# A change to a kernel

A Trainium2 kernel in Tile. Each change is traced through the code before it is run; then its result is given, and at the end why.

## The inputs

From the reference program:

~~~python
D_MODEL = 1024
BATCH = 1
SEQ = 1024
DEPTH = 1
MEM_TOKENS = 256
EPS = 1e-6
GLA_HEADS = 4
GLA_DK = 64
GLA_DV = 128
GLA_GATE_RANK = 16
GLA_GATE_NORM = 16.0
GLA_CHUNK = 64
MLA_HEADS = 8
MLA_Q_RANK = 256
MLA_KV_RANK = 128
MLA_NOPE = 64
MLA_ROPE = 32
MLA_QK = MLA_NOPE + MLA_ROPE
MLA_V = 64
ROPE_THETA = 10000.0
Q_BLOCK = 128
XA_HEADS = 4
XA_HEAD_DIM = 128
D_FF = 2816
CONV_W = 3
GLA_QK_W = GLA_HEADS * GLA_DK
GLA_V_W = GLA_HEADS * GLA_DV
MLA_OUT_W = MLA_HEADS * MLA_V
MIX_WIDTH = GLA_V_W + MLA_OUT_W
IN_SPLITS = (GLA_QK_W, GLA_QK_W, GLA_V_W, GLA_GATE_RANK, GLA_V_W, MLA_Q_RANK, MLA_KV_RANK, MLA_ROPE)
IN_WIDTH = int(sum(IN_SPLITS))
IN_SPLIT_POINTS = tuple(int(p) for p in np.cumsum(IN_SPLITS)[:-1])
kernel_name = "hymba_gla_mla_memxattn_convffn"
~~~

The reference program's inputs, by name, type and shape:

~~~text
x: float32 [1, 1024, 1024]
mem: float32 [1, 256, 1024]
positions: int32 [1, 1024]
norm_mix: float32 [1, 1024]
w_in: float32 [1, 1024, 1968]
gla_gate_w2: float32 [1, 16, 256]
gla_gate_b: float32 [1, 256]
gla_out_norm: float32 [1, 128]
mla_q_a_norm: float32 [1, 256]
mla_w_uq: float32 [1, 256, 768]
mla_kv_a_norm: float32 [1, 128]
mla_w_ukv: float32 [1, 128, 1024]
mla_q_norm: float32 [1, 96]
mla_k_norm: float32 [1, 96]
w_out: float32 [1, 1024, 1024]
norm_xa: float32 [1, 1024]
norm_mem: float32 [1, 1024]
xa_w_q: float32 [1, 1024, 512]
xa_w_kv: float32 [1, 1024, 1024]
xa_q_norm: float32 [1, 128]
xa_k_norm: float32 [1, 128]
xa_w_o: float32 [1, 512, 1024]
norm_ffn: float32 [1, 1024]
ffn_w_gate: float32 [1, 1024, 2816]
ffn_w_up: float32 [1, 1024, 2816]
ffn_conv_w: float32 [1, 3, 2816]
ffn_conv_b: float32 [1, 2816]
ffn_w_down: float32 [1, 2816, 1024]
~~~

## The kernel

This version passes the check below. Parts that the changes do not touch are left out, as marked.

~~~python
from contextlib import ExitStack
import numpy as np
import concourse.bacc as bacc
import concourse.bass as bass
import concourse.tile as tile
from concourse import mybir
from concourse.bass_utils import run_bass_kernel_spmd
from concourse.masks import make_identity
F32 = mybir.dt.float32
F32R = mybir.dt.float32r
BF16 = mybir.dt.bfloat16
I32 = mybir.dt.int32
# ... lines 13 to 15 left out
AX = mybir.AxisListType
P = 128
S = 1024
D = 1024
NB = S // P
KD = D // P
EPS = 1e-6
GH, GDK, GDV, GRANK = 4, 64, 128, 16
MH, MQR, MKVR, NOPE, ROPE, MQK, MV = 8, 256, 128, 64, 32, 96, 64
XH, XD, MEM = 4, 128, 256
F = 2816
NF = F // P
C_Q, C_K, C_V, C_A, C_OG, C_CQ, C_CKV, C_PE, C_END = 0, 256, 512, 1024, 1040, 1552, 1808, 1936, 1968
NEG = -1.0e30
def build(tc, a, out, dbg=None):
    nc = tc.nc
    dbg = dbg or (lambda *_: None)
    es = ExitStack()
    PSUM = bass.MemoryType.PSUM
    const = es.enter_context(tc.tile_pool(name="const", bufs=1))
    big = es.enter_context(tc.tile_pool(name="big", bufs=8))
    def psum(name):
        return tc.tile_pool(name=name, bufs=1, space=PSUM, reuse_waits="tile")
    def pool(name, side=None):
        return tc.tile_pool(name=name, bufs=1, reuse_waits="tile", **({"side": side} if side else {}))
    def k16(shape, dt, name):
        return big.tile(shape, dt, name=name, tag="k16", bufs=8)
    mm = nc.tensor.matmul
    def act(o, i, f, **kw):
        nc.scalar.activation(out=o, in_=i, func=f, **kw)
    def tt(o, x, y, op, eng=None):
        (eng or nc.vector).tensor_tensor(out=o, in0=x, in1=y, op=op)
    def stt(o, x, s, y, op0, op1):
        nc.vector.scalar_tensor_tensor(out=o, in0=x, scalar=s, in1=y, op0=op0, op1=op1)
    def f32(ap):
        return ap.bitcast(F32)
    def split(hi, lo, src, gain=None):
        if gain is None:
            act(hi, src, AF.Copy)
            tt(lo, src, f32(hi), ALU.subtract)
        else:
            act(hi, src, AF.Copy, scale=gain)
            stt(lo, src, gain, f32(hi), ALU.mult, ALU.subtract)
    def mm3(o, pairs, last=True):
        n = len(pairs)
        for i, (lh, ll, rh, rl) in enumerate(pairs):
            mm(o, lhsT=ll, rhs=rh, start=i == 0, stop=False)
            mm(o, lhsT=lh, rhs=rl, start=False, stop=False)
            mm(o, lhsT=lh, rhs=rh, start=False, stop=last and i == n - 1)
    ident = const.tile([P, P], F32, name="ident")
    make_identity(nc, ident)
    identb = const.tile([P, P], BF16, name="identb")
    nc.vector.tensor_copy(out=identb, in_=ident)
    maskb = const.tile([P, P], BF16, name="maskb")
    nc.gpsimd.memset(maskb, 0.0)
    nc.gpsimd.affine_select(out=maskb, in_=maskb, pattern=[[-1, P]], compare_op=ALU.is_ge,
                            fill=NEG, base=0, channel_multiplier=1)
    mask8 = const.tile([P, P], mybir.dt.int8, name="mask8")
    nc.gpsimd.memset(mask8, 1.0)
    nc.gpsimd.affine_select(out=mask8, in_=mask8, pattern=[[1, P]], compare_op=ALU.is_ge,
                            fill=0.0, base=0, channel_multiplier=-1)
    umat = const.tile([P, P], F32, name="umat")
# ... lines 78 to 81 left out
    R_CW, R_CB, R_XQ, R_XK, R_MQ, R_MK, R_NM, R_NX, R_MEM = 0, 66, 88, 89, 90, 91, 92, 100, 108
    cols = const.tile([P, P], F32, name="cols")
    def rows_load():
        rows = p1c.tile([P, P], F32, name="rows")
        nc.vector.memset(rows, 0.0)
        ld = nc.scalar.dma_start
        ld(out=rows[R_NM:R_NM + 8, :], in_=a["norm_mix"].rearrange("o (r c) -> (o r) c", c=P))
        ld(out=rows[R_CW:R_CW + 66, :], in_=a["ffn_conv_w"].rearrange("o w (r c) -> (o w r) c", c=P))
        ld(out=rows[R_CB:R_CB + 22, :], in_=a["ffn_conv_b"].rearrange("o (r c) -> (o r) c", c=P))
        ld(out=rows[R_XQ:R_XQ + 1, :], in_=a["xa_q_norm"])
        ld(out=rows[R_XK:R_XK + 1, :], in_=a["xa_k_norm"])
        ld(out=rows[R_MQ:R_MQ + 1, 0:NOPE], in_=a["mla_q_norm"][:, 0:NOPE])
# ... lines 94 to 100 stand in the diff
    def col(r):
        return cols[:, r:r + 1]
    alr = const.tile([P, NB, GRANK + 1], F32, name="alr")
    sspe = const.tile([P, NB], F32, name="sspe")
    xsrow = const.tile([P, NB, XH], F32, name="xsrow")
    nc.vector.memset(alr[:, :, GRANK:GRANK + 1], 1.0)
    smp = es.enter_context(tc.tile_pool(name="smp", bufs=1))
    def small(shape, name, bufs=3):
        return smp.tile(shape, F32, name=name, tag=name, bufs=bufs)
    def rsqrt(dst, ssq, n, inv, post=None, nm="rs"):
        ms = small([P, 8], nm + "_m", 2)[:, 0:n]
        nc.vector.tensor_scalar(out=ms, in0=ssq, scalar1=inv, scalar2=EPS, op0=ALU.mult, op1=ALU.add)
# ... lines 113 to 115 left out
        nc.vector.tensor_scalar(out=yi, in0=yi, scalar1=-1, scalar2=0x5F3759DF, op0=ALU.mult, op1=ALU.add)
        tq = small([P, 8], nm + "_t", 2)[:, 0:n]
        for i in range(3):
            tt(tq, yy, yy, ALU.mult)
            stt(tq, tq, -0.5, ms, ALU.mult, ALU.mult)
            stt(dst if (i == 2 and post is None) else yy, tq, 1.5, yy, ALU.add, ALU.mult)
        if post is not None:
            nc.vector.tensor_scalar(out=dst, in0=yy, scalar1=post, scalar2=None, op0=ALU.mult)
    epsc = const.tile([P, 1], F32, name="epsc")
    nc.vector.memset(epsc, EPS)
    def rsqrt_act(dst, ssq, n, inv, post=None, nm="ra"):
        yy = small([P, 8], nm + "_y", 2)[:, 0:n]
        act(yy, ssq, AF.Ln, scale=inv, bias=epsc)
        act(yy, yy, AF.Exp, scale=-0.5)
        ms = small([P, 8], nm + "_m", 2)[:, 0:n]
        nc.vector.tensor_scalar(out=ms, in0=ssq, scalar1=inv, scalar2=EPS, op0=ALU.mult, op1=ALU.add)
        tq = small([P, 8], nm + "_t", 2)[:, 0:n]
        tt(tq, yy, yy, ALU.mult)
        stt(tq, tq, -0.5, ms, ALU.mult, ALU.mult)
        stt(yy if post else dst, tq, 1.5, yy, ALU.add, ALU.mult)
        if post is not None:
            nc.vector.tensor_scalar(out=dst, in0=yy, scalar1=post, scalar2=None, op0=ALU.mult)
    def load_piece(pl, dram, r0, c0, n, name, gain=None, kts=2, rb=2, wb=10):
        raw = pl.tile([P, kts, n], F32, name=f"raw_{name}", tag="raw", bufs=rb)
        nc.sync.dma_start(out=raw, in_=dram[r0:r0 + kts * P, c0:c0 + n].rearrange("(k p) n -> p k n", p=P))
        hi = pl.tile([P, kts, n], F32R, name=f"hi_{name}", tag="w", bufs=wb)
        lo = pl.tile([P, kts, n], F32R, name=f"lo_{name}", tag="w", bufs=wb)
        if gain is None:
            split(hi, lo, raw)
        else:
            for j in range(kts):
                split(hi[:, j], lo[:, j], raw[:, j], col(gain + r0 // P + j))
        return hi, lo
    def load_chunk(pl, dram, c0, n, nk, name, gain=None):
        ps = [load_piece(pl, dram, 2 * P * i, c0, n, f"{name}{i}", gain) for i in range(nk // 2)]
        return [(ps[k // 2][0][:, k % 2], ps[k // 2][1][:, k % 2]) for k in range(nk)]
    def transpose_block(srcs, hi, lo, tp):
        for k, s_ in enumerate(srcs):
            nc.tensor.transpose(tp[:, k, :], s_, ident)
        split(hi, lo, tp)
    def xblk(lst, t):
        return lst[t // 4][:, :, (t % 4) * P:(t % 4 + 1) * P]
    def norm_transpose(src, hi, lo, pl, tp, gain=None, tag="hn", nb=2):
        xn = pl.tile([P, D], F32, name="xn", tag=tag, bufs=nb)
        ss = small([P, 1], "nss")
        act(xn, src, AF.Square, accum_out=ss)
        r = small([P, 1], "nr")
        rsqrt_act(r, ss, 1, 1.0 / D)
        if gain is None:
            nc.vector.tensor_scalar(out=xn, in0=src, scalar1=r, scalar2=None, op0=ALU.mult)
# ... lines 166 to 197 stand in the diff
        r = small([P, 1], "nr")
# ... lines 199 to 209 stand in the diff
    rt1 = p1c.tile([P, 6, NB, 16], F32, name="rt1", tag="raw", bufs=2)
    ktab = p1c.tile([P, 4, NB, 16], F32, name="ktab")
    ang, kq, kh, sn, cs, rtmp = [rt1[:, i] for i in range(6)]
    posi = const.tile([P, NB], I32, name="posi")
    nc.scalar.dma_start(out=posi, in_=a["positions"].rearrange("o (t p) -> p (o t)", p=P))
    posf = const.tile([P, NB], F32, name="posf")
    nc.vector.tensor_copy(out=posf, in_=posi)
    inv = const.tile([P, 16], F32, name="inv")
# ... lines 218 to 220 left out
    tt(ang, posf.unsqueeze(2).broadcast_to(shp), inv.unsqueeze(1).broadcast_to(shp), ALU.mult)
    MAGIC = 12582912.0
    nc.vector.tensor_scalar(out=kq, in0=ang, scalar1=float(np.float32(1 / (2 * np.pi))), scalar2=MAGIC,
                            op0=ALU.mult, op1=ALU.add)
    nc.vector.tensor_scalar(out=kq, in0=kq, scalar1=MAGIC, scalar2=None, op0=ALU.subtract)
    nc.vector.tensor_scalar(out=kh, in0=kq, scalar1=MAGIC * 2048, scalar2=None, op0=ALU.add)
# ... lines 227 to 229 left out
    for i in range(4):
        q = 2.0 ** (np.floor(np.log2(rem)) - 11)
        v = np.floor(rem / q) * q if i < 3 else float(np.float32(rem))
        pieces.append(float(v))
        rem -= v
    for i, c in enumerate(pieces):
        stt(ang, kh, -c, ang, ALU.mult, ALU.add)
        stt(ang, kq, -c, ang, ALU.mult, ALU.add)
    PI = float(np.nextafter(np.float32(np.pi), np.float32(0)))
    nc.vector.tensor_scalar(out=ang, in0=ang, scalar1=PI, scalar2=-PI, op0=ALU.min, op1=ALU.max)
    act(sn, ang, AF.Sin)
    act(ang, ang, AF.Abs)
    nc.vector.tensor_scalar(out=ang, in0=ang, scalar1=-1.0, scalar2=float(np.float32(np.pi / 2)),
# ... lines 243 to 271 stand in the diff
        for m_ in range(2):
            for hf in range(2):
                o = pj(512)
                mm3(o, [(W[k][0][:, m_ * P:(m_ + 1) * P], W[k][1][:, m_ * P:(m_ + 1) * P], xh[hf][:, k], xl[hf][:, k])
# ... lines 276 to 281 stand in the diff
    nc.sync.dma_start(out=w2[GRANK:GRANK + 1, :], in_=a["gla_gate_b"])
    qbd = g.tile([P, 2, 2, 2, P], F32, name="qbd")
    attb = [g.tile([P, GH, P], F32, name=f"attb{i}") for i in range(1)]
    st = [g.tile([P, 2, 256], F32, name=f"st{i}") for i in range(2)]
    for z in [qbd] + attb + st:
        nc.gpsimd.memset(z, 0.0)
    def gla(pr):
        tok = slice(pr * 256, (pr + 1) * 256)
        def gt(name, shape=[P, 2, 256], bufs=1):
            return g.tile(shape, F32, name=name, tag=name, bufs=bufs)
        ap_ = gl([GRANK + 1, 2, P], "alrp")
        for b in range(2):
# ... lines 294 to 299 stand in the diff
        la = gt("la")
        act(la, z, AF.Abs)
# ... lines 302 to 307 stand in the diff
                mm(cp[:, hp, b * P:(b + 1) * P], lhsT=la[:, b, hp * P:(hp + 1) * P], rhs=umat, start=True, stop=True)
        cum, e1, e2, e3 = gt("cum"), gt("e1"), gt("e2"), gt("e3")
        nc.vector.tensor_copy(out=cum, in_=cp)
        act(e1, cp, AF.Exp)
        act(e2, cp, AF.Exp, scale=-1.0)
        cv = cum.rearrange("p h (c i) -> p (h c) i", i=64)
        tt(e3.rearrange("p h (c i) -> p (h c) i", i=64), cv[:, :, 63:64].broadcast_to([P, 8, 64]), cv, ALU.subtract)
        act(e3, e3, AF.Exp)
        dec = small([P, 2, 2, 2], "dec", 2)
        nc.vector.tensor_copy(out=dec, in_=e1.rearrange("p h (b c i) -> p h b c i", c=2, i=64)[:, :, :, :, 63])
        d128 = small([P, 2, 2, 1], "d128", 2)
        tt(d128, dec[:, :, :, 0:1], dec[:, :, :, 1:2], ALU.mult)
        e1v = e1.rearrange("p h (b i) -> p h b i", b=2)
        for par in range(2):
            r = slice(64 * par, 64 * par + 64)
            tt(qbd[r, :, :, par], e1v[r], qkT[r, 0:2, tok].rearrange("p h (b i) -> p h b i", b=2), ALU.mult)
        tt(e1, e1, qkT[:, 0:2, tok], ALU.mult)
        tt(e2, e2, qkT[:, 2:4, tok], ALU.mult)
        tt(e3, e3, qkT[:, 2:4, tok], ALU.mult)
        tt(e1v[:, :, :, 64:128], e1v[:, :, :, 64:128], dec[:, :, :, 0:1].broadcast_to([P, 2, 2, 64]), ALU.mult)
        ke2 = cum.rearrange("p h (b i) -> p h b i", b=2)
        e3v = e3.rearrange("p h (b i) -> p h b i", b=2)
# ... lines 330 to 361 stand in the diff
                       start=True, stop=True)
                for par in range(2):
                    r = slice(64 * par, 64 * par + 64)
                    c = slice(128 * par, 128 * par + 128)
                    for hp in range(2):
                        if t == 0:
# ... lines 368 to 373 stand in the diff
            nc.vector.tensor_reduce(out=ss, in_=osq, axis=AX.X, op=ALU.add)
            r = small([P, GH], "gr", 2)
# ... lines 376 to 387 stand in the diff
        nc.vector.tensor_reduce(out=ss[:, 0:1], in_=sq[:, 0:256], axis=AX.X, op=ALU.add)
        nc.vector.tensor_reduce(out=ss[:, 1:2], in_=sq[:, 256:384], axis=AX.X, op=ALU.add)
        nc.vector.tensor_reduce(out=sspe[:, t:t + 1], in_=sq[:, 384:416], axis=AX.X, op=ALU.add)
        nc.vector.tensor_scalar(out=ss[:, 1:2], in0=ss[:, 1:2], scalar1=2.0, scalar2=None, op0=ALU.mult)
        r = small([P, 2], "cr")
        rsqrt(r, ss, 2, 1.0 / MQR)
        act(kpe[:, t], o[:, 384:416], AF.Copy)
        stt(ctm[:, t, 0:256], o[:, 0:256], r[:, 0:1], cgain[:, 0:256], ALU.mult, ALU.mult)
        stt(ctm[:, t, 256:384], o[:, 256:384], r[:, 1:2], cgain[:, 256:384], ALU.mult, ALU.mult)
        rtm = small([P, 16], "rtm", 2)
        tt(krot[:, t, 0:16], kpe[:, t, 0:16], ktab[:, 0, t], ALU.mult)
        tt(rtm, kpe[:, t, 16:32], ktab[:, 1, t], ALU.mult)
        tt(krot[:, t, 0:16], krot[:, t, 0:16], rtm, ALU.subtract)
        tt(krot[:, t, 16:32], kpe[:, t, 16:32], ktab[:, 2, t], ALU.mult)
# ... lines 402 to 452 stand in the diff
        nc.vector.tensor_reduce(out=ss[:, 4:8], in_=sq[:, :, 0:NOPE], axis=AX.X, op=ALU.add)
        nc.vector.tensor_scalar(out=ss[:, 4:8], in0=ss[:, 4:8], scalar1=sspe[:, t:t + 1], scalar2=None, op0=ALU.add)
        sq = m.tile([P, 4, MQK], F32, name="msq", tag="msq", bufs=1)
        tt(sq, qn, qn, ALU.mult, nc.gpsimd)
# ... lines 457 to 463 stand in the diff
        tt(kn[:, :, NOPE:], krot[:, t].unsqueeze(1).broadcast_to([P, 4, ROPE]), rk.broadcast_to([P, 4, ROPE]), ALU.mult)
        rt = m.tile([P, 2, 4, 16], F32, name="rt", tag="rt", bufs=1)
        x1, x2 = qn[:, :, 64:80], qn[:, :, 80:96]
        def tb(i):
            return tab[:, i, t].unsqueeze(1).broadcast_to([P, 4, 16])
        pe_ = nc.gpsimd
        tt(rt[:, 0], x2, tb(1), ALU.mult, pe_)
        tt(rt[:, 1], x1, tb(3), ALU.mult, pe_)
        tt(x1, x1, tb(0), ALU.mult, pe_)
# ... lines 473 to 536 stand in the diff
        KTl = k16([MQK, 4, S], F32R, f"KTl{gi}")
# ... lines 538 to 566 stand in the diff
    qps = psum("qps"); qpc = qps.__enter__()
    def tp3():
        return qpc.tile([P, KD, P], F32, name="tp", tag="tp", bufs=2)
    def pj3(shape=[P, 512], name="pj", bufs=3):
        return qpc.tile(shape, F32, name=name, tag=name, bufs=bufs)
    oh, ol, hh = [], [], []
    for hf in range(2):
        oh.append(k16([P, KD, 512], F32R, f"oh{hf}"))
        ol.append(k16([P, KD, 512], F32R, f"ol{hf}"))
        for t in range(4 * hf, 4 * hf + 4):
            srcs = [og[:, t, k * P:(k + 1) * P] for k in range(4)]
            srcs += [VO[i][:, t, k * P:(k + 1) * P] for i in range(2) for k in range(2)]
            transpose_block(srcs, xblk(oh, t), xblk(ol, t), tp3())
    for hf in range(2):
        hh.append(k16([P, 4, D], F32, f"hh{hf}"))
        nc.sync.dma_start(out=hh[hf], in_=a["x"][hf * 512:(hf + 1) * 512, :].rearrange("(t p) n -> p t n", p=P))
    h_ = [hh[t // 4][:, t % 4] for t in range(NB)]
    for n in range(2):
        W = load_chunk(p3c, a["w_out"], n * 512, 512, KD, f"wo{n}")
        for t in range(NB):
            o = pj3()
            mm3(o, [(xblk(oh, t)[:, k], xblk(ol, t)[:, k], W[k][0], W[k][1]) for k in range(KD)])
            hs = h_[t][:, n * 512:(n + 1) * 512]
            tt(hs, hs, o, ALU.add)
# ... lines 591 to 593 left out
    def hn_half(hf):
        hnh[hf] = k16([P, KD, 512], F32R, f"hnh{hf}")
        hnl[hf] = k16([P, KD, 512], F32R, f"hnl{hf}")
        for t in range(4 * hf, 4 * hf + 4):
            norm_transpose(h_[t], xblk(hnh, t), xblk(hnl, t), p3c, tp3())
    def heads_norm(o, post, dst):
        xs = p3c.tile([P, XH, XD], F32, name="xs", tag="xs", bufs=2)
        act(xs, o.rearrange("p (h d) -> p h d", h=XH), AF.Copy)
        xsq = p3c.tile([P, XH, XD], F32, name="xsq", tag="xsq", bufs=1)
        act(xsq, xs, AF.Square)
        ss = small([P, XH], "xss", 2)
        nc.vector.tensor_reduce(out=ss, in_=xsq, axis=AX.X, op=ALU.add)
        rsqrt_act(dst, ss, XH, 1.0 / XD, post=post)
        return xs
    hn_half(0)
    xk16 = k16([P, 2, XH, MEM], F32R, "xk16")
    mn = k16([P, 2, KD, MEM], F32R, "mn")
# ... lines 611 to 614 left out
    for n in range(2):
        W = load_chunk(p3c, a["xa_w_kv"], n * 512, 512, KD, f"xkv{n}", R_MEM)
        for b in range(2):
            bs = slice(b * P, (b + 1) * P)
            o = pj3()
            mm3(o, [(mn[:, 0, k, bs], mn[:, 1, k, bs], W[k][0], W[k][1]) for k in range(KD)])
            if n == 1:
                nc.vector.tensor_copy(out=xv[:, b], in_=o)
                continue
            r = small([P, XH], "xr", 2)
            xs = heads_norm(o, None, r)
            tt(xs, xs, r.unsqueeze(2).broadcast_to([P, XH, XD]), ALU.mult)
            tp = pj3([P, XH, P], "xt", 1)
            for h in range(XH):
                nc.tensor.transpose(tp[:, h], xs[:, h], ident)
            split(xk16[:, 0, :, bs], xk16[:, 1, :, bs], tp, col(R_XK))
    QX = []
    W = load_chunk(p3c, a["xa_w_q"], 0, 512, KD, "xq", R_NX)
    for hf in range(2):
        if hf:
            hn_half(1)
        qx = k16([P, 2, XH, 512], F32R, f"qx{hf}")
        QX.append(qx)
        for t in range(4 * hf, 4 * hf + 4):
            ts_ = slice((t % 4) * P, (t % 4 + 1) * P)
            o = pj3()
            mm3(o, [(xblk(hnh, t)[:, k], xblk(hnl, t)[:, k], W[k][0], W[k][1]) for k in range(KD)])
            xs = heads_norm(o, float(XD ** -0.5), xsrow[:, t])
            tp = pj3([P, XH, P], "xt", 1)
            for h in range(XH):
                nc.tensor.transpose(tp[:, h], xs[:, h], ident)
            split(qx[:, 0, :, ts_], qx[:, 1, :, ts_], tp, col(R_XQ))
    qps.__exit__(None, None, None)
    p3.__exit__(None, None, None)
    p4 = pool("p4"); p4c = p4.__enter__()
    aps = psum("aps"); apc = aps.__enter__()
    def pa(shape, name, tag, bufs):
        return apc.tile(shape, F32, name=name, tag=tag, bufs=bufs)
# ... lines 653 to 657 left out
    def xa_scores(t):
        hf, ts_ = t // 4, slice((t % 4) * P, (t % 4 + 1) * P)
        s_ = pa([P, XH, MEM], "XS", "XS", 1)
        for h in range(XH):
            mm3(s_[:, h], [(QX[hf][:, 0, h, ts_], QX[hf][:, 1, h, ts_], xk16[:, 0, h], xk16[:, 1, h])])
        mx = small([P, XH], "xmx", 2)
        nc.vector.tensor_reduce(out=mx, in_=s_, axis=AX.X, op=ALU.max, negate=True)
        tt(mx, mx, xsrow[:, t], ALU.mult)
        p = p4c.tile([P, XH, MEM], F32, name="xp", tag="xp", bufs=2)
        rs = small([P, XH], "xrs", 2)
        for h in range(XH):
            act(p[:, h], s_[:, h], AF.Exp, scale=xsrow[:, t, h:h + 1], bias=mx[:, h:h + 1], accum_out=rs[:, h:h + 1])
        ri = small([P, XH], "xri", 2)
        nc.vector.reciprocal(out=ri, in_=rs)
        tt(p, p, ri.unsqueeze(2).broadcast_to([P, XH, MEM]), ALU.mult)
        return p
    def xa_out(t, p):
        hf = t // 4
        op_ = pa([P, XH, P], "XO", "XO", 1)
        for hh_ in range(2):
            tp = pa([P, 2, 2, P], "XPT", "XPT", 1)
            for h in range(2):
                for b in range(2):
                    nc.tensor.transpose(tp[:, h, b], p[:, 2 * hh_ + h, b * P:(b + 1) * P], ident)
            pT = p4c.tile([P, 2, 2, P], F32, name="xpT", tag="xpT", bufs=2)
            if hh_:
                act(pT, tp, AF.Copy)
            else:
                nc.vector.tensor_copy(out=pT, in_=tp)
            for h in range(2):
                h4 = 2 * hh_ + h
                for b in range(2):
                    mm(op_[:, h4], lhsT=xv[:, b, h4 * XD:(h4 + 1) * XD], rhs=pT[:, h, b], start=b == 0, stop=b == 1)
        oT = p4c.tile([P, 2, XH, P], F32R, name="xoT", tag="xoT", bufs=1)
        split(oT[:, 0], oT[:, 1], op_)
        for n in range(2):
            o = pa([P, 512], "xo", "xo", 2)
            mm3(o, [(oT[:, 0, k], oT[:, 1, k], WO[n][k // 2][0][:, k % 2], WO[n][k // 2][1][:, k % 2])
                    for k in range(XH)])
            hs = h_[t][:, n * 512:(n + 1) * 512]
            tt(hs, hs, o, ALU.add)
        if t % 4 == 0:
            fh.append(k16([P, KD, 512], F32R, f"fh{hf}"))
            fl.append(k16([P, KD, 512], F32R, f"fl{hf}"))
        norm_transpose(h_[t], xblk(fh, t), xblk(fl, t), p4c, pa([P, KD, P], "ftp", "ftp", 1), gain=fgain, tag="fn", nb=1)
    p_ = xa_scores(0)
    for t in range(NB):
        p_n = xa_scores(t + 1) if t < NB - 1 else None
# ... lines 706 to 709 left out
    aps.__exit__(None, None, None)
    p4.__exit__(None, None, None)
    xvp.__exit__(None, None, None)
    fp = pool("ffn"); fc = fp.__enter__()
    fps = psum("fps"); fpc = fps.__enter__()
    def fw(dram, f, name):
        raw = fc.tile([P, KD, P], F32, name=f"r{name}", tag="raw", bufs=3)
        nc.sync.dma_start(out=raw, in_=dram[:, f * P:(f + 1) * P].rearrange("(k p) n -> p k n", p=P))
        hi = fc.tile([P, KD, P], F32R, name=f"h{name}", tag="gw", bufs=6)
        lo = fc.tile([P, KD, P], F32R, name=f"l{name}", tag="gw", bufs=6)
        split(hi, lo, raw)
        return hi, lo
    FB = 2
    gbuf = [None]
    def gate_up(f):
# ... lines 725 to 740 left out
        gh, gl = gbuf[0][:, f % FB, 0], gbuf[0][:, f % FB, 1]
        split(gh, gl, c)
        return gh, gl
    def down_w(f):
        raw = fc.tile([P, D], F32, name="rd", tag="raw", bufs=3)
# ... lines 746 to 785 left out
    for name, shape in _INS.items():
# ... lines 787 to 794 left out
~~~

## The check

Each version is built for the chip and then run in the instruction-level simulator with its race detector on. The run must end, and the outputs must be finite and agree with the reference within bounds. A version can fail by a data race, a semaphore race, a deadlock, NaN or inf, wrong values, a read of memory that it has not written, or a refusal by the build. The simulator fills memory that was never written with NaN and refuses most reads of bytes that still belong to an earlier tile. Tile gives a tile its slot at its first write; tiles of one tag take their slots in the order in which the code first writes them, while other ready work may be reordered; a deadlock over slots is found when the kernel is built.

## Change 1, to the kernel above

~~~diff
--- before.py
+++ after.py
@@ -94,7 +94,7 @@
         ld(out=rows[R_MK:R_MK + 1, 0:NOPE], in_=a["mla_k_norm"][:, 0:NOPE])
         ld(out=rows[R_NX:R_NX + 8, :], in_=a["norm_xa"].rearrange("o (r c) -> (o r) c", c=P))
         ld(out=rows[R_MEM:R_MEM + 8, :], in_=a["norm_mem"].rearrange("o (r c) -> (o r) c", c=P))
-        cps = gl([P, P], "cps")
+        cps = pj(P, name="cps")
         nc.tensor.transpose(cps, rows, ident)
         nc.vector.tensor_copy(out=cols, in_=cps)
         nc.vector.memset(cols[64:96, R_MQ:R_MQ + 2], 1.0)
@@ -166,32 +166,46 @@
         else:
             stt(xn, src, r, gain, ALU.mult, ALU.mult)
         transpose_block([xn[:, k * P:(k + 1) * P] for k in range(KD)], hi, lo, tp)
-    glps = psum("glps"); gps = glps.__enter__()
-    def gl(shape, name):
-        return gps.tile(shape, F32, name=name, tag="gl", bufs=1)
+    sched = tc.manual_schedule(engines={mybir.EngineType.PE})
+    sched.__enter__()
+    active = []
+    def bg(n=1, width=2):
+        for _ in range(n):
+            if not active:
+                return
+            gen = active.pop(0)
+            try:
+                next(gen)
+            except StopIteration:
+                continue
+            active.insert(min(width - 1, len(active)), gen)
+    def drain():
+        while active:
+            bg()
+    psx = psum("psx"); pxc = psx.__enter__()
+    def pj(n=512, shape=None, name="pj"):
+        t_ = pxc.tile(shape or [P, 512], F32, name=name, tag="pj", bufs=3)
+        return t_ if shape else t_[:, 0:n]
+    yx = psum("yx"); yxc = yx.__enter__()
+    def tp1():
+        return yxc.tile([P, KD, P], F32, name="tp", tag="tp", bufs=2)
     p1 = pool("p1"); p1c = p1.__enter__()
-    pp = psum("p1ps"); ppc = pp.__enter__()
     xp = pool("xp", "right"); xpc = xp.__enter__()
     xh = [k16([P, KD, 512], F32R, f"xh{i}") for i in range(2)]
     xl = [k16([P, KD, 512], F32R, f"xl{i}") for i in range(2)]
-    def bcast(pl, name, o, src):
+    def bcast(o, src):
         nc.scalar.dma_start(out=o, in_=src.partition_broadcast(P).rearrange("p o n -> p (o n)"))
         return o
     cgain = p1c.tile([P, 384], F32, name="cgain")
     ogain = p1c.tile([P, GDV], F32, name="ogain")
     kpe = p1c.tile([P, NB, ROPE], F32, name="kpe")
-    def pj(n, name="pj"):
-        return ppc.tile([P, 512], F32, name=name, tag="pj", bufs=3)[:, 0:n]
-    def tp1():
-        return ppc.tile([P, KD, P], F32, name="tp", tag="tp", bufs=2)
-    for t in range(NB):
+    xbs = []
+    def xload(t):
         xb = xpc.tile([P, D], F32, name="xb", tag="xb", bufs=3)
         nc.sync.dma_start(out=xb, in_=a["x"][t * P:(t + 1) * P, :])
-        if t == 0:
-            rows_load()
-            bcast(p1c, "cg", cgain[:, 0:256], a["mla_q_a_norm"])
-            bcast(p1c, "cg", cgain[:, 256:384], a["mla_kv_a_norm"])
-            bcast(p1c, "og", ogain, a["gla_out_norm"])
+        xbs.append(xb)
+    def xnorm(t):
+        xb = xbs[t]
         ss = small([P, 1], "nss")
         tp = tp1()
         act(tp.rearrange("p k i -> p (k i)"), xb, AF.Square, accum_out=ss)
@@ -199,11 +213,51 @@
         rsqrt(r, ss, 1, 1.0 / D)
         nc.vector.tensor_scalar(out=xb, in0=xb, scalar1=r, scalar2=None, op0=ALU.mult)
         transpose_block([xb[:, k * P:(k + 1) * P] for k in range(KD)], xblk(xh, t), xblk(xl, t), tp)
+    xload(0)
+    rows_load()
+    bcast(cgain[:, 0:256], a["mla_q_a_norm"])
+    bcast(cgain[:, 256:384], a["mla_kv_a_norm"])
+    bcast(ogain, a["gla_out_norm"])
+    def chunk(c0, n, name, consume, pre=None):
+        W = load_chunk(p1c, a["w_in"], c0, n, KD, name, R_NM)
+        for t in range(NB):
+            if pre:
+                pre(t)
+            o = pj(n)
+            for k in range(KD):
+                x_h, x_l = xblk(xh, t)[:, k], xblk(xl, t)[:, k]
+                mm(o, lhsT=x_l, rhs=W[k][0], start=k == 0, stop=False)
+                mm(o, lhsT=x_h, rhs=W[k][1], start=False, stop=False)
+                mm(o, lhsT=x_h, rhs=W[k][0], start=False, stop=k == KD - 1)
+                if k % 2:
+                    bg()
+            consume(o, t)
+    og = k16([P, NB, 512], F32, "og")
+    def use_og1(o, t):
+        act(alr[:, t, 0:GRANK], o[:, 0:GRANK], AF.Copy)
+        act(og[:, t, 0:256], o[:, GRANK:272], AF.Silu)
+    def use_og2(o, t):
+        act(og[:, t, 256:512], o, AF.Silu)
+        tt(og[:, t].rearrange("p (h v) -> p h v", h=GH), og[:, t].rearrange("p (h v) -> p h v", h=GH),
+           ogain.unsqueeze(1).broadcast_to([P, GH, GDV]), ALU.mult, nc.gpsimd)
+    def pre0(t):
+        if t == 0:
+            xnorm(0)
+        if t + 1 < NB:
+            xload(t + 1)
+            xnorm(t + 1)
+    chunk(C_A, 272, "wa", use_og1, pre0)
     xp.__exit__(None, None, None)
-    def proj(W, n, t):
-        o = pj(n)
-        mm3(o, [(xblk(xh, t)[:, k], xblk(xl, t)[:, k], W[k][0], W[k][1]) for k in range(KD)])
-        return o
+    yx.__exit__(None, None, None)
+    chunk(C_A + 272, 256, "wg", use_og2)
+    vt = k16([P, NB, 512], F32, "vt")
+    vdone = [0]
+    def use_v(j):
+        def f(o, t):
+            nc.vector.tensor_copy(out=vt[:, t, 256 * j:256 * (j + 1)], in_=o)
+            vdone[0] += j
+        return f
+    chunk(C_V, 256, "wv0", use_v(0))
     tab = const.tile([P, 4, NB, 16], F32, name="tab")
     krot = const.tile([P, NB, ROPE], F32, name="krot")
     shp = [P, NB, 16]
@@ -243,29 +297,13 @@
                             op0=ALU.mult, op1=ALU.add)
     act(cs, ang, AF.Sin)
     rg = const.tile([P, 2, ROPE], F32, name="rg")
-    bcast(const, "rg", rg[:, 0], a["mla_q_norm"][:, NOPE:])
-    bcast(const, "rg", rg[:, 1], a["mla_k_norm"][:, NOPE:])
+    bcast(rg[:, 0], a["mla_q_norm"][:, NOPE:])
+    bcast(rg[:, 1], a["mla_k_norm"][:, NOPE:])
     for j, o in ((0, tab), (1, ktab)):
         g1 = rg[:, j, 0:16].unsqueeze(1).broadcast_to(shp)
         g2 = rg[:, j, 16:32].unsqueeze(1).broadcast_to(shp)
         for i, (x, g_) in enumerate(((cs, g1), (sn, g2), (cs, g2), (sn, g1))):
             tt(o[:, i], x, g_, ALU.mult)
-    og = k16([P, NB, 512], F32, "og")
-    vt = k16([P, NB, 512], F32, "vt")
-    c0 = C_V
-    for ci, n in enumerate((348, 346, 346)):
-        W = load_chunk(p1c, a["w_in"], c0, n, KD, f"wv{ci}", R_NM)
-        for t in range(NB):
-            o = proj(W, n, t)
-            for lo_, hi_, dst, kind in ((C_V, C_A, vt, 0), (C_A, C_OG, alr, 0), (C_OG, C_CQ, og, 1)):
-                x0, x1 = max(lo_, c0), min(hi_, c0 + n)
-                if x0 < x1:
-                    (act(dst[:, t, x0 - lo_:x1 - lo_], o[:, x0 - c0:x1 - c0], AF.Silu) if kind else
-                     nc.vector.tensor_copy(out=dst[:, t, x0 - lo_:x1 - lo_], in_=o[:, x0 - c0:x1 - c0]))
-            if ci == 2:
-                tt(og[:, t].rearrange("p (h v) -> p h v", h=GH), og[:, t].rearrange("p (h v) -> p h v", h=GH),
-                   ogain.unsqueeze(1).broadcast_to([P, GH, GDV]), ALU.mult, nc.gpsimd)
-        c0 += n
     qkT = k16([P, 4, S], F32, "qkT")
     for mh in range(2):
         W = load_chunk(p1c, a["w_in"], C_Q + 256 * mh, 256, KD, f"wq{mh}", R_NM)
@@ -276,6 +314,9 @@
                         for k in range(KD)])
                 act(qkT[:, 2 * mh + m_, hf * 512:(hf + 1) * 512], o, AF.Copy, scale=(GDK ** -0.5 if mh == 0 else 1.0))
     tc.keep_in_program_order(nc.scalar.preload_act_table_set("natural_log_exp_and_others"))
+    gps = psum("gps"); gpc = gps.__enter__()
+    def gl(shape, name):
+        return gpc.tile(shape, F32, name=name, tag="gl", bufs=5)
     glp = pool("gla", "right"); g = glp.__enter__()
     w2 = g.tile([GRANK + 1, 256], F32, name="w2")
     nc.sync.dma_start(out=w2[0:GRANK, :], in_=a["gla_gate_w2"])
@@ -294,6 +335,7 @@
             nc.tensor.transpose(ap_[:, b], alr[:, 2 * pr + b, :], ident)
         alT = gt("alT", [GRANK + 1, 2, P])
         nc.vector.tensor_copy(out=alT, in_=ap_)
+        yield
         z = gl([P, 2, 256], "z")
         for b in range(2):
             mm(z[:, b], lhsT=alT[:, b], rhs=w2, start=True, stop=True)
@@ -302,6 +344,8 @@
         act(la, la, AF.Exp, scale=-1.0)
         act(la, la, AF.Ln, bias=1.0)
         stt(la, z, 0.0, la, ALU.min, ALU.subtract)
+        yield
+        yield
         cp = gl([P, 2, 256], "cum")
         for hp in range(2):
             for b in range(2):
@@ -330,32 +374,31 @@
         e2v = e2.rearrange("p h (b i) -> p h b i", b=2)
         tt(ke2[:, :, :, 0:64], e3v[:, :, :, 0:64], dec[:, :, :, 1:2].broadcast_to([P, 2, 2, 64]), ALU.mult)
         nc.gpsimd.tensor_copy(out=ke2[:, :, :, 64:128], in_=e3v[:, :, :, 64:128])
+        yield
+        yield
+        yield
+        yield
         for b in range(2):
             t = 2 * pr + b
             s_old, s_new = st[t % 2], st[(t + 1) % 2]
+            while vdone[0] <= t:
+                yield
             at = gl([P, GH, P], "att")
             for hp in range(2):
                 mm(at[:, 2 * hp:2 * hp + 2], lhsT=e2v[:, hp, b], rhs=qbd[:, hp, b], start=True, stop=True)
             for hp in range(2):
                 mm(at[0:64, 2 * hp:2 * hp + 2, 64:128], lhsT=e3v[:, hp, b, 0:64], rhs=qbd[:, hp, b, :, 64:128],
                    start=True, stop=True)
-            ab = attb[0]
-            nc.vector.copy_predicated(out=ab, mask=mask8.unsqueeze(1).broadcast_to([P, GH, P]), data=at)
-            o = gl([P, GH, GDV], "go")
-            for h in range(GH):
-                hp = h // 2
-                if t and h % 2 == 0:
-                    mm(o[:, h:h + 2].rearrange("p h v -> p (h v)"), lhsT=e1v[:, hp, b], rhs=s_old[:, hp, :],
-                       start=True, stop=False)
-                mm(o[:, h], lhsT=ab[:, h], rhs=vt[:, t, h * P:(h + 1) * P], start=t == 0, stop=(t == 0) or h % 2 == 1)
-            osb = gt("osb", [P, GH, GDV])
-            act(osb, o, AF.Copy)
             if t < NB - 1:
                 kt = gl([P, 256], "ket")
                 for hp in range(2):
                     nc.tensor.transpose(kt[:, hp * P:(hp + 1) * P], ke2[:, hp, b], ident)
                 ktm = gt("ktm", [P, 256])
                 act(ktm, kt, AF.Copy)
+            ab = attb[0]
+            nc.vector.copy_predicated(out=ab, mask=mask8.unsqueeze(1).broadcast_to([P, GH, P]), data=at)
+            yield
+            if t < NB - 1:
                 ds = gl([P, 2, 256], "dS")
                 for hp in range(2):
                     mm(ds[:, hp], lhsT=ktm[:, hp * P:(hp + 1) * P], rhs=vt[:, t, hp * 256:(hp + 1) * 256],
@@ -368,6 +411,16 @@
                             nc.vector.tensor_copy(out=s_new[r, hp, c], in_=ds[r, hp, c])
                         else:
                             stt(s_new[r, hp, c], s_old[r, hp, c], d128[r, hp, b], ds[r, hp, c], ALU.mult, ALU.add)
+                yield
+            o = gl([P, GH, GDV], "go")
+            for h in range(GH):
+                hp = h // 2
+                if t and h % 2 == 0:
+                    mm(o[:, h:h + 2].rearrange("p h v -> p (h v)"), lhsT=e1v[:, hp, b], rhs=s_old[:, hp, :],
+                       start=True, stop=False)
+                mm(o[:, h], lhsT=ab[:, h], rhs=vt[:, t, h * P:(h + 1) * P], start=t == 0, stop=(t == 0) or h % 2 == 1)
+            osb = gt("osb", [P, GH, GDV])
+            act(osb, o, AF.Copy)
             osq = la.rearrange("p b (h v) -> p (b h) v", v=GDV)
             act(osq, osb, AF.Square)
             ss = small([P, GH], "gss", 2)
@@ -376,12 +429,14 @@
             rsqrt_act(r, ss, GH, 1.0 / GDV, nm="rg")
             tt(osb, osb, r.unsqueeze(2).broadcast_to([P, GH, GDV]), ALU.mult)
             tt(og[:, t], og[:, t], osb.rearrange("p h v -> p (h v)"), ALU.mult)
-    for i in range(4):
-        gla(i)
+            yield
+    def gla_all():
+        for i in range(4):
+            yield from gla(i)
+    active.append(gla_all())
+    chunk(C_V + 256, 256, "wv1", use_v(1))
     ctm = k16([P, NB, 384], F32, "ctm")
-    W = load_chunk(p1c, a["w_in"], C_CQ, 416, KD, "wc", R_NM)
-    for t in range(NB):
-        o = proj(W, 416, t)
+    def use_c(o, t):
         sq = p1c.tile([P, 416], F32, name="csq", tag="csq", bufs=1)
         act(sq, o, AF.Square)
         ss = small([P, 2], "css")
@@ -402,51 +457,48 @@
         rtm = small([P, 16], "rtm", 2)
         tt(rtm, kpe[:, t, 0:16], ktab[:, 3, t], ALU.mult)
         tt(krot[:, t, 16:32], krot[:, t, 16:32], rtm, ALU.add)
-    pp.__exit__(None, None, None)
+    chunk(C_CQ, 416, "wc", use_c)
     p1.__exit__(None, None, None)
-    mlp = pool("mla"); m = mlp.__enter__()
-    mps = psum("mps"); mpc = mps.__enter__()
+    ppl = pool("prep"); m = ppl.__enter__()
     AH = 2
-    NPB = 4
-    prn = [0, 0]
-    def pr_(shape, name):
-        prn[0] += 1
-        if prn[1] and prn[0] % 2:
-            return gl(shape, name)
-        return mpc.tile(shape, F32, name=name, tag="pr", bufs=1)
     def mla_weights(gi):
-        qh = m.tile([P, 2, 384], F32R, name="uqh", tag="uqh", bufs=1)
-        ql = m.tile([P, 2, 384], F32R, name="uql", tag="uql", bufs=1)
+        qh = m.tile([P, 2, 384], F32R, name="uqh", tag="uqh", bufs=2)
+        ql = m.tile([P, 2, 384], F32R, name="uql", tag="uql", bufs=2)
         for k in range(2):
-            raw = m.tile([P, 384], F32, name="uqraw", tag="uraw", bufs=1)
+            raw = m.tile([P, 384], F32, name="uqraw", tag="uraw", bufs=2)
             nc.sync.dma_start(out=raw, in_=a["mla_w_uq"][k * P:(k + 1) * P, gi * 384:(gi + 1) * 384])
             split(qh[:, k], ql[:, k], raw)
-        raw = m.tile([P, 512], F32, name="ukraw", tag="uraw", bufs=1)
+        raw = m.tile([P, 512], F32, name="ukraw", tag="uraw", bufs=2)
         nc.sync.dma_start(out=raw, in_=a["mla_w_ukv"][:, gi * 512:(gi + 1) * 512])
-        kh_ = m.tile([P, 512], F32R, name="ukh", tag="ukh", bufs=1)
-        kl_ = m.tile([P, 512], F32R, name="ukl", tag="ukl", bufs=1)
+        kh_ = m.tile([P, 512], F32R, name="ukh", tag="ukh", bufs=2)
+        kl_ = m.tile([P, 512], F32R, name="ukl", tag="ukl", bufs=2)
         split(kh_, kl_, raw)
         return qh, ql, kh_, kl_
-    def mla_prep(gi, t, wts, KTh, KTl, V):
-        prn[1] = gi
-        qh, ql, kh_, kl_ = wts
+    qt_ready = {}
+    qt_pool = [None]
+    def mla_prep(gi, t):
+        if gi == len(grps):
+            grps.append(group(gi))
+        (qh, ql, kh_, kl_), KTh, KTl, vo = grps[gi]
+        V = vo[:, 0]
         tok = slice(t * P, (t + 1) * P)
-        cp = pr_([P, 3, P], "ctp")
+        cp = pj(shape=[P, 3, P], name="ctp")
         for k in range(3):
             nc.tensor.transpose(cp[:, k], ctm[:, t, k * P:(k + 1) * P], ident)
-        ch = m.tile([P, 3, P], F32R, name="cTh", tag="cTh", bufs=1)
-        cl = m.tile([P, 3, P], F32R, name="cTl", tag="cTl", bufs=1)
+        ch = m.tile([P, 3, P], F32R, name="cTh", tag="cTh", bufs=2)
+        cl = m.tile([P, 3, P], F32R, name="cTl", tag="cTl", bufs=2)
         split(ch, cl, cp)
+        yield
         ss = small([P, 8], "mss", 2)
-        kv = pr_([P, 512], "kv")
+        kv = pj(shape=[P, 512], name="kv")
         mm3(kv, [(ch[:, 2], cl[:, 2], kh_, kl_)])
         kv4 = kv.rearrange("p (h x) -> p h x", h=4)
-        kn = m.tile([P, 4, MQK], F32, name="kn", tag="kn", bufs=1)
+        kn = m.tile([P, 4, MQK], F32, name="kn", tag="kn", bufs=2)
         act(kn[:, :, 0:NOPE], kv4[:, :, 0:NOPE], AF.Copy)
         act(V[:, t].rearrange("p (h v) -> p h v", h=4), kv4[:, :, NOPE:], AF.Copy)
-        q = pr_([P, 384], "q")
+        q = pj(384, name="q")
         mm3(q, [(ch[:, k], cl[:, k], qh[:, k], ql[:, k]) for k in range(2)])
-        qn = m.tile([P, 4, MQK], F32, name="qn", tag="qn", bufs=1)
+        qn = m.tile([P, 4, MQK], F32, name="qn", tag="qn", bufs=2)
         act(qn.rearrange("p h x -> p (h x)"), q, AF.Copy)
         sq = m.tile([P, 4, MQK], F32, name="msq", tag="msq", bufs=1)
         tt(sq[:, :, 0:NOPE], kn[:, :, 0:NOPE], kn[:, :, 0:NOPE], ALU.mult, nc.gpsimd)
@@ -457,7 +509,7 @@
         nc.vector.tensor_reduce(out=ss[:, 0:4], in_=sq, axis=AX.X, op=ALU.add)
         r8 = small([P, 8], "mr", AH + 2)
         rsqrt_act(r8, ss, 8, 1.0 / MQK, nm="rm")
-        srow = small([P, 4], "srow", AH + 2)
+        srow = small([P, 4], "srow", AH + 3)
         nc.vector.tensor_scalar(out=srow, in0=r8[:, 0:4], scalar1=float(MQK ** -0.5), scalar2=None, op0=ALU.mult)
         rk = r8[:, 4:8].unsqueeze(2)
         tt(kn[:, :, 0:NOPE], kn[:, :, 0:NOPE], rk.broadcast_to([P, 4, NOPE]), ALU.mult)
@@ -473,64 +525,22 @@
         tt(x1, x1, rt[:, 0], ALU.subtract, pe_)
         tt(x2, x2, tb(2), ALU.mult, pe_)
         tt(x2, x2, rt[:, 1], ALU.add, pe_)
-        kp = pr_([MQK, 4, P], "kTp")
+        yield
+        yield
+        yield
+        kp = pj(shape=[MQK, 4, P], name="kTp")
         for h in range(4):
             nc.tensor.transpose(kp[:, h], kn[:, h], ident)
         split(KTh[:, :, tok], KTl[:, :, tok], kp, cols[0:MQK, R_MK:R_MK + 1])
-        qp = pr_([MQK, 4, P], "qTp")
+        qp = pj(shape=[MQK, 4, P], name="qTp")
         for h in range(4):
             nc.tensor.transpose(qp[:, h], qn[:, h], ident)
-        QTh = m.tile([MQK, 4, P], F32R, name="QTh", tag="QTh", bufs=AH + 1)
-        QTl = m.tile([MQK, 4, P], F32R, name="QTl", tag="QTl", bufs=AH + 1)
+        QTh = qt_pool[0].tile([MQK, 4, P], F32R, name="QTh", tag="QTh", bufs=AH + 1)
+        QTl = qt_pool[0].tile([MQK, 4, P], F32R, name="QTl", tag="QTl", bufs=AH + 1)
         split(QTh, QTl, qp, cols[0:MQK, R_MQ:R_MQ + 1])
-        return QTh, QTl, srow
+        qt_ready[gi, t] = (QTh, QTl, srow)
     evac = [0]
-    def mla_attn(gi, t, QTh, QTl, srow, KTh, KTl, V, O):
-        nb = t + 1
-        parts = [(0, nb)] if nb <= 4 else [(0, (nb + 1) // 2), ((nb + 1) // 2, nb)]
-        nh = len(parts)
-        ops_ = mpc.tile([P, 4, MV], F32, name="mo", tag="O", bufs=1)
-        rs = small([P, 2, 4], "mrs", 2)
-        for h in range(4):
-            sb, pb = [], []
-            mx = small([P, 2], "mx")
-            for b, (k0, k1) in enumerate(parts):
-                s_ = mpc.tile([P, 4, P], F32, name="S", tag="S", bufs=5)
-                sv = s_[:, 0:k1 - k0].rearrange("p k i -> p (k i)")
-                sb.append((s_, sv))
-                ks = slice(k0 * P, k1 * P)
-                mm3(sv, [(QTh[:, h], QTl[:, h], KTh[:, h, ks], KTl[:, h, ks])], last=b < nh - 1)
-                if b == nh - 1:
-                    mm(s_[:, k1 - k0 - 1], lhsT=identb, rhs=maskb, start=False, stop=True)
-                nc.vector.tensor_reduce(out=mx[:, b:b + 1], in_=sv, axis=AX.X, op=ALU.max, negate=True)
-            nb_ = small([P, 1], "nb")
-            if nh == 1:
-                tt(nb_, mx[:, 0:1], srow[:, h:h + 1], ALU.mult)
-            else:
-                stt(nb_, mx[:, 0:1], mx[:, 1:2], srow[:, h:h + 1], ALU.min, ALU.mult)
-            for b, (k0, k1) in enumerate(parts):
-                p = m.tile([P, 4, P], F32, name="p", tag="p", bufs=NPB)
-                act(p[:, 0:k1 - k0].rearrange("p k i -> p (k i)"), sb[b][1], AF.Exp, scale=srow[:, h:h + 1],
-                    bias=nb_, accum_out=rs[:, b, h:h + 1])
-                pb.append(p)
-            for b, (k0, k1) in enumerate(parts):
-                tp = sb[b][0]
-                for k in range(k0, k1):
-                    nc.tensor.transpose(tp[:, k - k0], pb[b][:, k - k0], ident)
-                pT = m.tile([P, 4, P], F32, name="pT", tag="pT", bufs=3)
-                evac[0] += 1
-                if evac[0] % 2:
-                    nc.vector.tensor_copy(out=pT[:, 0:k1 - k0], in_=tp[:, 0:k1 - k0])
-                else:
-                    act(pT[:, 0:k1 - k0], tp[:, 0:k1 - k0], AF.Copy)
-                for k in range(k0, k1):
-                    mm(ops_[:, h], lhsT=pT[:, k - k0], rhs=V[:, k, h * MV:(h + 1) * MV], start=k == 0, stop=k == t)
-        ri = small([P, 4], "mri", 2)
-        if nh == 2:
-            tt(rs[:, 0], rs[:, 0], rs[:, 1], ALU.add)
-        nc.vector.reciprocal(out=ri, in_=rs[:, 0])
-        tt(O[:, t].rearrange("p (h v) -> p h v", h=4), ops_, ri.unsqueeze(2).broadcast_to([P, 4, MV]), ALU.mult)
-    VO = []
+    VO, grps = [], []
     def group(gi):
         wts = mla_weights(gi)
         KTh = k16([MQK, 4, S], F32R, f"KTh{gi}")
@@ -538,29 +548,110 @@
         vo = k16([P, 2, NB, 256], F32, f"vo{gi}")
         VO.append(vo[:, 1])
         return wts, KTh, KTl, vo
-    grps = [group(0)]
-    todo = [(gi, t) for gi in range(2) for t in range(NB)]
-    ready = []
-    def advance():
-        if todo:
-            gi, t = todo.pop(0)
-            if gi == len(grps):
-                grps.append(group(gi))
-            G = grps[gi]
-            ready.append(mla_prep(gi, t, G[0], G[1], G[2], G[3][:, 0]))
-    for _ in range(AH):
-        advance()
-    for gi in range(2):
-        for t in range(NB):
-            advance()
-            G = grps[gi]
-            mla_attn(gi, t, *ready.pop(0), G[1], G[2], G[3][:, 0], G[3][:, 1])
+    blocks = [(gi, t) for gi in range(2) for t in range(NB)]
+    started = [0]
+    def start(upto):
+        while started[0] < min(upto, len(blocks)):
+            active.append(mla_prep(*blocks[started[0]]))
+            started[0] += 1
+    qtp = None
+    while active:
+        bg()
+    glp.__exit__(None, None, None)
+    gps.__exit__(None, None, None)
     dbg("ogla", og)
+    atp = pool("attn", "right"); am = atp.__enter__()
+    qt_pool[0] = am
+    aps_ = psum("aps_"); mpc = aps_.__enter__()
+    start(2)
+    class Blk:
+        pass
+    def stage_a(u):
+        gi, t, h = u.gi, u.t, u.h
+        u.nb = nb = t + 1
+        u.parts = parts = [(0, nb)] if nb <= 4 else [(0, (nb + 1) // 2), ((nb + 1) // 2, nb)]
+        nh = len(parts)
+        QTh, QTl, srow = qt_ready[gi, t]
+        _, KTh, KTl, vo = grps[gi]
+        if h == 0:
+            u.blk.ops = mpc.tile([P, 4, MV], F32, name="mo", tag="O", bufs=1)
+            u.blk.rs = small([P, 2, 4], "mrs", 3)
+        sb = []
+        u.sb, u.pb = sb, []
+        mx = small([P, 2], "mx")
+        for b, (k0, k1) in enumerate(parts):
+            s_ = mpc.tile([P, 4, P], F32, name="S", tag="S", bufs=4)
+            sv = s_[:, 0:k1 - k0].rearrange("p k i -> p (k i)")
+            sb.append((s_, sv))
+            ks = slice(k0 * P, k1 * P)
+            mm3(sv, [(QTh[:, h], QTl[:, h], KTh[:, h, ks], KTl[:, h, ks])], last=b < nh - 1)
+            if b == nh - 1:
+                mm(s_[:, k1 - k0 - 1], lhsT=identb, rhs=maskb, start=False, stop=True)
+            nc.vector.tensor_reduce(out=mx[:, b:b + 1], in_=sv, axis=AX.X, op=ALU.max, negate=True)
+        nb_ = small([P, 1], "nb")
+        if nh == 1:
+            tt(nb_, mx[:, 0:1], srow[:, h:h + 1], ALU.mult)
+        else:
+            stt(nb_, mx[:, 0:1], mx[:, 1:2], srow[:, h:h + 1], ALU.min, ALU.mult)
+        for b, (k0, k1) in enumerate(parts):
+            p = am.tile([P, 4, P], F32, name="p", tag="p", bufs=5)
+            act(p[:, 0:k1 - k0].rearrange("p k i -> p (k i)"), sb[b][1], AF.Exp, scale=srow[:, h:h + 1],
+                bias=nb_, accum_out=u.blk.rs[:, b, h:h + 1])
+            u.pb.append(p)
+    def stage_b(u):
+        u.pT = []
+        for b, (k0, k1) in enumerate(u.parts):
+            tp = u.sb[b][0]
+            for k in range(k0, k1):
+                nc.tensor.transpose(tp[:, k - k0], u.pb[b][:, k - k0], ident)
+            pT = am.tile([P, 4, P], F32, name="pT", tag="pT", bufs=3)
+            evac[0] += 1
+            if evac[0] % 2:
+                nc.vector.tensor_copy(out=pT[:, 0:k1 - k0], in_=tp[:, 0:k1 - k0])
+            else:
+                act(pT[:, 0:k1 - k0], tp[:, 0:k1 - k0], AF.Copy)
+            u.pT.append(pT)
+    def stage_c(u):
+        gi, t, h = u.gi, u.t, u.h
+        V, O = grps[gi][3][:, 0], grps[gi][3][:, 1]
+        for b, (k0, k1) in enumerate(u.parts):
+            for k in range(k0, k1):
+                mm(u.blk.ops[:, h], lhsT=u.pT[b][:, k - k0], rhs=V[:, k, h * MV:(h + 1) * MV], start=k == 0, stop=k == t)
+        if h == 3:
+            rs = u.blk.rs
+            ri = small([P, 4], "mri", 2)
+            if len(u.parts) == 2:
+                tt(rs[:, 0], rs[:, 0], rs[:, 1], ALU.add)
+            nc.vector.reciprocal(out=ri, in_=rs[:, 0])
+            tt(O[:, t].rearrange("p (h v) -> p h v", h=4), u.blk.ops, ri.unsqueeze(2).broadcast_to([P, 4, MV]), ALU.mult)
+    qb, qc = [], []
+    def flush(lb, lc):
+        while len(qc) > lc:
+            stage_c(qc.pop(0))
+        while len(qb) > lb:
+            u = qb.pop(0)
+            stage_b(u)
+            qc.append(u)
+    for bi, (gi, t) in enumerate(blocks):
+        start(bi + AH + 1)
+        while (gi, t) not in qt_ready:
+            bg()
+        blk = Blk()
+        for h in range(4):
+            u = Blk()
+            u.gi, u.t, u.h, u.blk = gi, t, h, blk
+            stage_a(u)
+            qb.append(u)
+            flush(2 if t < 4 else 1, 0)
+            bg(1 if t < 4 else 2)
+    flush(0, 0)
+    flush(0, 0)
     dbg("omla0", VO[0]); dbg("omla1", VO[1])
-    mps.__exit__(None, None, None)
-    mlp.__exit__(None, None, None)
-    glp.__exit__(None, None, None)
-    glps.__exit__(None, None, None)
+    sched.__exit__(None, None, None)
+    aps_.__exit__(None, None, None)
+    atp.__exit__(None, None, None)
+    ppl.__exit__(None, None, None)
+    psx.__exit__(None, None, None)
     xvp = pool("xv"); xvc = xvp.__enter__()
     xv = xvc.tile([P, 2, 512], F32, name="xv")
     p3 = pool("p3"); p3c = p3.__enter__()
~~~

### Trace

1. Inventory, in the diff's order.
- `rows_load`: `cps` moves from `gl` to `pj`.
- Prologue: `tc.manual_schedule` over PE, generator queue `active`/`bg`, PSUM pools `psx` (pj, 3) and `yx` (tp, 2). `xload`/`xnorm` are split.
- `chunk`: gate/og, og and v0 projections. `xp` and `yx` close.
- Rotary tables move after v0; `bcast` loses arguments; the old v/og loop goes.
- `gps` (gl, 5). `gla` becomes a generator, with state update before `go`.
- v1 and c chunks run with GLA interleaved; `p1` closes and `prep` opens.
- `mla_prep` becomes a generator with doubled buffers; QT tiles come from `attn`.
- Attention is split into `stage_a/b/c` with queues `qb`, `qc`; pool closes are rearranged.

2. PSUM banks. `tp` is [128, 8, 128] fp32 = 4096 bytes, two banks each. `psx` 3 + `yx` 4 = 7. After `yx.__exit__`, `psx` 3 + `gps` 5 = 8. After `gps.__exit__`, `psx` 3 + S 4 + O 1 = 8. The Trainium skill's PSUM page gives eight banks of 2 KiB per partition; each total fits. Later `qps` needs tp 4 + pj 3 + xt 1 = 8 after `psx` has closed. Exits are last-in first-out: `yx`, `gps`, `aps_`, then `psx`.

3. SBUF in bytes. `prep`: uqh/uql 3072·4 = 12288, uraw 4096, ukh/ukl 8192, cTh/cTl 6144, kn and qn 6144, msq 1536, rt 512, total 38912. `attn`: QT 2048·6 = 12288, p 10240, pT 6144, total 28672. Together 67584.
The GLA pool: w2 1024, qbd 4096, attb 2048, st 4096, alT 1024, five 2048 tiles 10240, osb 2048, ktm 1024, total 25600. The old `mla` pool: 20480 + QT 12288 + p 8192 + pT 6144 = 47104, beside GLA 72704. The new peaks, 67584 and 38912 + 25600 = 64512, are below that. `p1` keeps its largest width, 416, so p1 + GLA does not grow. `smp` grows by one `srow` slot (16 bytes, padded to 32) and one `mrs` slot (32 bytes) per partition. The left and right pools also close in stack order.

4. Is `cols` written before its readers? `xload(0)` and `rows_load()` run before `chunk(C_A, ...)`, whose `load_chunk(..., R_NM)` reads `col`. `cps = pj(P, name="cps")` is a [128, 128] view, and `pj` and `p1c` are bound by then. It closes.

5. First chunk. t=0: `xnorm(0)`, `xload(1)`, `xnorm(1)`, then matmuls on block 0. t=3 prepares block 4, the first write of `xh[1]`. t=7 prepares nothing and reads block 7, prepared at t=6. tp has two slots and each is evacuated by `split`; xb has three. No PE transpose comes later in program order than a matmul needing it.

6. Column ranges. 1024+272 = 1296: columns 0..15 go to `alr`, 16..271 are 1040..1295 and go to og 0..255. `C_A + 272` = 1296 with 256 columns ends at 1552 = C_OG + 512. V: 512..767 and 768..1023 to `256 * j`. C: 1552 plus 416 = 1968. Silu covers both og halves, and the gain multiply follows the second. All columns are covered once.

7. Weight slots. A chunk takes 8 of 10 `w` tiles; the third tile of the next chunk waits on matmuls already earlier in PE order. `rt1` shares `raw` with no `raw` tile first written between its writes and its last read, so that wait also ends. No cycle.

8. k16 slots (8). xh, xl 4, og 5, vt 6, qkT 7, ctm 8. Group 0 takes three: the xh/xl readers end with chunk `wc`. Group 1 needs three more: og, ctm, KTh0, KTl0, vo0 are five live, vt and qkT having been released once `while active: bg()` drained GLA. 5 + 3 = 8, exactly full, without a wait on later work.

9. GLA waits in Python: `while vdone[0] <= t: yield`. `use_v(0)` adds 0 and `use_v(1)` adds 1 per block. During `wv1` the generator yields and the chunk goes on; after it the count is 8, above t=7. Each block t reads `vt[:, t, ...]` only after both halves are written in code order. `gla_all` is one generator, so `la`, `cum`, `e1`..`e3` with bufs 1 are never shared by two pairs.

10. Does moving the state update before `go` spoil `s_old`? t=0 writes st[1] and reads no state in `o`. t=1 writes st[0] from st[1], then `go` reads st[1]. t=2 writes st[1], whose reader `go` of t=1 came earlier. t=7 skips the update and reads st[1], written at t=6. The buffers differ by parity, so values stand. `ab` is written before the yield and read by `go` before the next block rewrites it. Every `gl` tile is consumed in its own segment or shortly after, at most one or two of five.

11. Scheduling of `mla_prep`. It has five segments. With [A, B, C], the insertion at `min(1, ...)` alternates A and B; C waits at index 2. A5 ends before B5, so kn, qn, cTh with two buffers suffice and completion is in block order. Hence `(gi, t) in qt_ready` implies KTh blocks 0..t and V blocks 0..t are written. A generator appended late, state [B, A, C], still gives B and A turns first. Group 1 is made by block (1,0), which runs its first segment before (1,1).
`vo`, KTh, KTl are first written in the code's order kv, kTp. pj tiles are at most kv and q, or kp and qp, each evacuated in its segment.

12. QT lifetime. `start(bi + AH + 1)` admits bi, bi+1, bi+2: three tiles for three buffers. Block bi+3 is admitted only after all four `stage_a` calls of bi, the last QTh and srow readers. srow has five.

13. S slots. t<4: two queued plus one new = 3. t=3 to 4: two single-part units plus two new parts = 4; flush(1) runs `stage_b` twice, leaving 2. t≥4: 2 + 2 = 4. (0,7) to (1,0): 2 + 1 = 3, flush(2) pops nothing, then h=1 makes 4 of 4, and the flush frees two. A unit already through `stage_b` has its evacuation issued, so its slot needs nothing later. Does p overflow? It peaks at 4 of 5.

14. pT: `stage_c` drains `qc` first, then `stage_b` adds two at most (two parts, or two single-part units at t=4). That is 2 of 3. The last two `flush(0, 0)` calls run b for the remaining unit, then c.

15. O and rs. `mo` has one slot, first written in `stage_c` h=0 of a block; the preceding block's h=3 `stage_c` reads it earlier. `rs` is first written in `stage_a`; the lag is under four units, so two blocks overlap in three buffers. Could the h groups lose partial sums? The skill's PSUM page says a first matmul clears the whole bank's bits, not data; each h finishes k=0..t inside one `stage_c`, so no two groups are open. The same holds for `at`.

16. S is reused for transposes. `stage_b` writes `u.sb[b][0]` after the Exp read; the transpose input is p, produced by that Exp, so the order is by data as well. Pools share banks with earlier ones through tile waits. GpSimd operands (og, sq, rt, ke2) are all SBUF.

17. Names: `proj`, `glps`, `mps`, `mlp` have no printed reader left; `drain` and `qtp` are unused. `manual_schedule`'s own rules are not printed, so it stays a residual risk. PE order in the code was consistent with every slot wait above.

18. Weighing. No fault was met. The riskiest access is the S tile at full occupancy, 4 of 4, under fixed PE order; `flush(2 if t < 4 else 1, 0)` closes it. Next is the KTh read of all earlier blocks, closed by the alternation in `bg`. The forecast is a pass.

Verdict before the run: it passes the check (chance of passing: 82 in 100).

### Result

The version passed the check.

## Why change 1 passed

A near version read memory that it had not written, or went out of bounds:

~~~text
RuntimeError: Attempt to read data for sbuf tensor vt_1213 (id: 130) accessed memory that's uninitialized
~~~

From that version to this one:

~~~diff
--- before.py
+++ after.py
@@ -251,4 +251,12 @@
     yx.__exit__(None, None, None)
     chunk(C_A + 272, 256, "wg", use_og2)
+    vt = k16([P, NB, 512], F32, "vt")
+    vdone = [0]
+    def use_v(j):
+        def f(o, t):
+            nc.vector.tensor_copy(out=vt[:, t, 256 * j:256 * (j + 1)], in_=o)
+            vdone[0] += j
+        return f
+    chunk(C_V, 256, "wv0", use_v(0))
     tab = const.tile([P, 4, NB, 16], F32, name="tab")
     krot = const.tile([P, NB, ROPE], F32, name="krot")
@@ -307,5 +315,4 @@
                 act(qkT[:, 2 * mh + m_, hf * 512:(hf + 1) * 512], o, AF.Copy, scale=(GDK ** -0.5 if mh == 0 else 1.0))
     tc.keep_in_program_order(nc.scalar.preload_act_table_set("natural_log_exp_and_others"))
-    vt = k16([P, NB, 512], F32, "vt")
     gps = psum("gps"); gpc = gps.__enter__()
     def gl(shape, name):
@@ -375,4 +382,6 @@
             t = 2 * pr + b
             s_old, s_new = st[t % 2], st[(t + 1) % 2]
+            while vdone[0] <= t:
+                yield
             at = gl([P, GH, P], "att")
             for hp in range(2):
@@ -426,9 +435,4 @@
             yield from gla(i)
     active.append(gla_all())
-    def use_v(j):
-        def f(o, t):
-            nc.vector.tensor_copy(out=vt[:, t, 256 * j:256 * (j + 1)], in_=o)
-        return f
-    chunk(C_V, 256, "wv0", use_v(0))
     chunk(C_V + 256, 256, "wv1", use_v(1))
     ctm = k16([P, NB, 384], F32, "ctm")
~~~

The easiest break is GLA running ahead of the value projection. `bg()` runs on every odd `k`, four times per block of a chunk, and code order decides whether `vt` has a writer before its read.

In the near version `gla_all()` was queued before `chunk(C_V, 256, "wv0", use_v(0))`, with no guard. Pair 0 has seven yields ahead of block 0, so the eighth `bg()` forms `at` and the ninth, in trip t=2 of wv0, issues the `ds` matmuls. With `hp` = 1 these read `vt[:, 0, 256:512]`, which only `use_v(1)` in the later wv1 chunk writes. The message names tensor `vt_1213` as uninitialized; that this read is the pair is likely, since the message gives no instruction.

Here wv0 finishes before GLA is queued, and `while vdone[0] <= t:` holds block t until `vdone[0] += j` has run with j = 1 for that block, after its copy is issued. The count reaches 8 in wv1, so block 7 passes and the final `while active:` loop ends. The deciding rule, from the code and the message: a read needs a writer earlier in code order, because Tile can order only accesses it has already traced.

On a chip. No chip run of this version is shown, and a pass in the simulator leaves that open.

The trace in hindsight. The forecast was right. Step 9 decided it: `use_v(0)` adds 0, `use_v(1)` adds 1, and each block waits for both halves. Step 18 ranked the S slots and the KTh reads as the riskiest and left out the `vt` guard, which the near version shows to be the place that broke. The pass settles the doubt in step 17 about `manual_schedule` for this build, and the slot counts of steps 8 and 11 to 14 as far as the build checks them. Step 17 left the rules of `manual_schedule` open because no line prints them.

To carry over. When a consumer becomes a generator interleaved with its producer, count the resumptions before its first read and find the line that holds it until every slice of that read, both column halves here, has been written in code order.
